# A change to a kernel

A Trainium2 kernel in Tile. Each change is traced through the code before it is run; then its result is given, and at the end why.

## The inputs

From the reference program:

~~~python
D_MODEL = 1024
BATCH = 1
SEQ = 512
DEPTH = 2
N_META = 16
CHUNK = 128
PAD = (-N_META) % CHUNK
RET_HEADS = 4
RET_DK = 48
RET_DV = 96
RET_QK = RET_HEADS * RET_DK
RET_W = RET_HEADS * RET_DV
POOL_WINDOWS = (2, 4, 8, 16)
POOL_GROUP = 64
POOL_W = len(POOL_WINDOWS) * POOL_GROUP
FOX_HEADS = 6
FOX_DH = 64
FOX_W = FOX_HEADS * FOX_DH
D_MIX = RET_W + POOL_W + FOX_W
IN_SPLITS = (RET_QK, RET_QK, RET_W, RET_W, POOL_W, FOX_W, FOX_W, FOX_W, FOX_HEADS)
D_IN = sum(IN_SPLITS)
D_FF = -(-8 * D_MODEL // (3 * 256)) * 256
ROPE_BASE = 10000.0
LN_EPS = 1e-5
NEG_INF = -1e30
ALPHA = (2.0 * DEPTH) ** 0.25
BETA = (8.0 * DEPTH) ** -0.25
kernel_name = 'hymba_style_retention_pool_fox_deepnorm'
_drawn_inputs = setup_inputs
def setup_inputs(seed: int = 0) -> dict:
    key = jax.random.key(seed)
    ks = jax.random.split(key, 20)
    f32 = jnp.float32
    x = jax.random.normal(ks[0], (BATCH, SEQ, D_MODEL), f32)
    meta = jax.random.normal(ks[1], (N_META, D_MODEL), f32)
    ln_emb_g = 1.0 + 0.01 * jax.random.normal(ks[2], (D_MODEL,), f32)
    ln_emb_b = 0.01 * jax.random.normal(ks[3], (D_MODEL,), f32)
    w_in = jax.random.normal(ks[4], (DEPTH, D_MODEL, D_IN), f32) * D_MODEL ** -0.5
    b_f = jax.random.uniform(ks[5], (DEPTH, FOX_HEADS), f32, 1.0, 4.0)
    ret_gn_g = 1.0 + 0.01 * jax.random.normal(ks[6], (DEPTH, RET_W), f32)
    pool_w = jax.random.normal(ks[7], (DEPTH, len(POOL_WINDOWS), POOL_GROUP, POOL_GROUP), f32) * POOL_GROUP ** -0.5
    pool_scale = 1.0 + 0.1 * jax.random.normal(ks[8], (DEPTH, POOL_W), f32)
    w_out = jax.random.normal(ks[9], (DEPTH, D_MIX, D_MODEL), f32) * (D_MIX ** -0.5) * BETA
    ln1_g = 1.0 + 0.01 * jax.random.normal(ks[10], (DEPTH, D_MODEL), f32)
    ln1_b = 0.01 * jax.random.normal(ks[11], (DEPTH, D_MODEL), f32)
    w_ffn1 = jax.random.normal(ks[12], (DEPTH, D_MODEL, D_FF), f32) * D_MODEL ** -0.5
    w_ffn3 = jax.random.normal(ks[13], (DEPTH, D_MODEL, D_FF), f32) * D_MODEL ** -0.5
    w_ffn2 = jax.random.normal(ks[14], (DEPTH, D_FF, D_MODEL), f32) * (D_FF ** -0.5) * BETA
    ln2_g = 1.0 + 0.01 * jax.random.normal(ks[15], (DEPTH, D_MODEL), f32)
    ln2_b = 0.01 * jax.random.normal(ks[16], (DEPTH, D_MODEL), f32)
    return {'x': x, 'meta': meta, 'ln_emb_g': ln_emb_g, 'ln_emb_b': ln_emb_b,
            'w_in': w_in, 'b_f': b_f, 'ret_gn_g': ret_gn_g, 'pool_w': pool_w,
            'pool_scale': pool_scale, 'w_out': w_out, 'ln1_g': ln1_g, 'ln1_b': ln1_b,
            'w_ffn1': w_ffn1, 'w_ffn3': w_ffn3, 'w_ffn2': w_ffn2,
            'ln2_g': ln2_g, 'ln2_b': ln2_b}
def setup_inputs(seed=0):
    import zlib
    import numpy as np
    out = dict(_drawn_inputs(seed))
    spreads = {}
    factors = {'ln_emb_g': 5.024,
     'ln_emb_b': 5.38,
     'ret_gn_g': 8.0,
     'ln1_g': 3.896,
     'ln1_b': 3.778,
     'ln2_g': 3.724,
     'ln2_b': 3.998}
    for name, (base, spread) in spreads.items():
        noise = np.random.default_rng([zlib.crc32(name.encode()), seed]).standard_normal(out[name].shape)
        drawn = base * np.exp(spread * noise) if base else spread * noise
        out[name] = __import__('jax').numpy.asarray(drawn.astype(out[name].dtype))
    for name, factor in factors.items():
        out[name] = (out[name] * factor).astype(out[name].dtype)
    return out
~~~

## The kernel

This version passes the check below. Parts that the changes do not touch are left out, as marked.

~~~python
from contextlib import ExitStack
import numpy as np
import concourse.bass as bass
import concourse.tile as tile
from concourse import mybir
from concourse._compat import with_exitstack
F32 = mybir.dt.float32
F32R = mybir.dt.float32r
BF16 = mybir.dt.bfloat16
AF = mybir.ActivationFunctionType
ALU = mybir.AluOpType
AX = mybir.AxisListType
PSUM = bass.MemoryType.PSUM
P = 128
D = 1024
KD = D // P
SEQ = 512
NM = 16
T = SEQ + NM
DFF = 2816
KF = DFF // P
KH = KF // 2
HEAD = 3
DEPTH = 2
ALPHA = (2.0 * DEPTH) ** 0.25
EPS = 1e-5
NA, NB = 272, 256
CH = [(0, 16), (16, 144), (144, 272), (272, 400), (400, 528)]
N_IN = 21
PV_L = 40
LAG = dict(T=16.0, g2=3.0, y2=2.0, q=1.5, kb=4.25, fb=3.21, q_1=1.5, kb_1=5.0, fb_1=3.45, rot=8.62, vt=2.86, kt=3.84, kv=1.23, kvo=2.5, rs=2.5, ro=6.35, rp=0.69, f=12.8, a=5.62, b=0.77, v0=9.72, k=3.2, s=0.99, p=2.78, pt=1.24, mt=2.77, u=5.1, rm=3.74, pm=3.74, mx=3.25, y=0.8, st=2.25, ap=2.42, g=2.1, ga=8.46, gn=6.42, gt=21.89, gs=0.33, gs2=0.86, gl=2.0, w=10.8, rot_1=10.43, vt_1=1.2, kt_1=6.88, kv_1=0.74, kvo_1=1.6, rs_1=2.81, ro_1=7.28, rp_1=0.48, f_1=11.9, k_1=1.95, s_1=1.7, p_1=2.78, pt_1=1.16, mt_1=2.85, u_1=6.42, rm_1=3.0, pm_1=3.72, mx_1=3.17, y_m0A=0.8, y2_m0A=2.0, st_m0A=3.75, ap_m0A=2.42, y_m0B=1.6, y2_m0B=2.5, st_m0B=2.2, ap_m0B=2.42, y_f0A=0.8, y2_f0A=2.0, st_f0A=3.75, ap_f0A=2.42, y_f0B=1.6, y2_f0B=2.5, st_f0B=3.52, ap_f0B=2.42, y_m1A=0.8, y2_m1A=2.0, st_m1A=3.75, ap_m1A=2.42, y_m1B=1.6, y2_m1B=2.5, st_m1B=2.2, ap_m1B=3.15)
CFG = dict(h0=2, h1=1, h2=0, h3=2, h4=1, h5=2, h6=1, h7=2, g0=2, g1=1, g2=0, g3=0, g4=0, g5=2, g6=2, g7=1, p0=1, p1=0, p2=0, p3=0, p4=0, p5=0, p6=0, p7=0, q0=0, q1=1, q2=0, q3=1, q4=0, q5=1, q6=0, q7=1, pw=2, a3=7, a4=5, e1=7, e2=7, ws=1, wf=0, i0=2, i1=0, i2=0, i3=2, o0=1, o1=1, o2=0, o3=1, o4=1, o5=0, o6=1, o7=1, n0=0, n1=0, n2=1, n3=1, s1=1, s2=0, s3=0, s4=0, s5=1, s6=0, s7=0, t1=1, t2=0, t3=0, t4=1, t5=0, t6=0, t7=0)
# ... lines 33 to 35 left out
class Piece:
    __slots__ = ("fn", "cost", "deps", "prio", "opens", "end")
    def __init__(self, fn, cost, deps, prio):
        self.fn, self.cost, self.deps, self.prio, self.end = fn, cost, deps, prio, None
        self.opens = []
    def holds(self, tag, n, *until):
        self.opens.append((tag, n, until or (self,)))
# ... lines 43 to 46 left out
    def add(self, fn, cost=0.0, deps=(), prio=None):
        self.n += 1
        p = Piece(fn, cost, [d for d in (d if isinstance(d, tuple) else (d, 0.0) for d in deps) if d[0] is not None],
                  (5 if prio is None else prio, self.n))
        self.open.append(p)
        return p
    def fits(self, p):
        for tag, n, _ in p.opens:
# ... lines 55 to 82 left out
def hymba_kernel(ctx: ExitStack, tc: tile.TileContext, d: dict, out: bass.AP):
# ... lines 84 to 86 left out
    xp = ctx.enter_context(tc.tile_pool(name="xp", bufs=1))
    yp = ctx.enter_context(tc.tile_pool(name="yp", bufs=23))
    wp = ctx.enter_context(tc.tile_pool(name="wp", bufs=4))
    rp = ctx.enter_context(tc.tile_pool(name="rp", bufs=3))
    sp = ctx.enter_context(tc.tile_pool(name="sp", bufs=2))
    ps_acc = ctx.enter_context(tc.tile_pool(name="ps_acc", bufs=2, space=PSUM))
    ps_one = ctx.enter_context(tc.tile_pool(name="ps_one", bufs=4, space=PSUM))
    plan = Plan({"acc": 2, "s2": 1, "one": 3, "tmp": 7, "y": 23, "Q": 2})
    late = ctx.enter_context(ExitStack())
    ps_s2 = late.enter_context(tc.tile_pool(name="ps_s2", bufs=1, space=PSUM))
    marks = {}
    def acc():
        return ps_acc.tile([P, 512], F32, tag="acc", name="acc")
    def one():
        return ps_one.tile([P, 512], F32, tag="one", name="one")
    def s2():
        return ps_s2.tile([P, 1024], F32, tag="s2", name="s2")
    def yslot(n=NA):
        return yp.tile([P, NA], F32, tag="y", name="y")[:, :n]
    def sub_lo(eng, lo, full, hi):
        return eng.tensor_tensor(lo, full, hi.bitcast(F32), op=ALU.subtract)
    def cload(name, shape, pool=None):
        t = (pool or const).tile(list(shape), F32, name=f"c_{name}")
        nc.sync.dma_start(t, d[name])
        return t
    chunks = []
    raws, loaded = [], []
    users, wf = {}, {}
    def add_chunks(src, n_total, eng=None):
        ids = []
        for c0 in range(0, n_total, 1024):
            ids.append(len(chunks))
            chunks.append((src[:, c0:min(n_total, c0 + 1024)], min(1024, n_total - c0), eng))
# ... lines 120 to 127 stand in the diff
    split = tuple((c, min(cut, c + (256 if CFG["wf"] else 1024)), nc.vector) for c in range(0, cut, 256 if CFG["wf"] else 1024))
    split += ((cut, 1024, nc.gpsimd),) if cut < 1024 else ()
    def ensure(upto):
        while len(loaded) < len(chunks) and len(loaded) <= upto:
            fetch(len(loaded))
# ... lines 133 to 139 stand in the diff
                for c0, c1, e in eng if type(eng) is tuple else ((0, n, eng),) if eng else split:
# ... lines 141 to 165 stand in the diff
        win_u.append([add_chunks(d["w_in"][l, m], 1024, quarters if l == 0 and m < CFG["pw"] else (None, nc.gpsimd, nc.vector)[CFG[f"i{m}"]] if l and m < 4 else None)
                      for m in range(N_IN)])
        wout_u.append({h: [add_chunks(d["w_out"][l, m], 1024, nc.gpsimd if CFG[f"o{m}"] else nc.vector)
                           for m in range(KD)] for h in "AB"})
        w13_u.append([])
        for fs, cut in ((KH, slice(0, KH * P)), (KF, slice(KH * P, DFF))):
            for f in range(2 * KF)[len(w13_u[l]):2 * fs]:
                w13_u[l].append(add_chunks(d["w13"][l, f], 1024, f"S{1 + f % 2}" if f >= 2 * HEAD else
                                           nc.gpsimd if f < 4 and CFG[f"n{f}"] else nc.vector))
            if l < DEPTH - 1:
                w2_u.append([add_chunks(d["w2a"][m][:, cut], KH * P, nc.vector) for m in (*range(KD), KD - 2)[:8 + (fs == KF)]])
        if l == DEPTH - 1:
            w2_u.append([add_chunks(d["w2b"][k], 1024, nc.vector) for k in range(KF)])
    def mm3(ps, w, j, hi, lo, first, last):
        wh, wl = w[:, 0, j * P:(j + 1) * P], w[:, 1, j * P:(j + 1) * P]
        nc.tensor.matmul(ps, lhsT=wh, rhs=hi, start=first, stop=False)
        nc.tensor.matmul(ps, lhsT=wh, rhs=lo, start=False, stop=False)
        nc.tensor.matmul(ps, lhsT=wl, rhs=hi, start=False, stop=last)
    def unit(u, xs, ks, n, evac, ahead, prio, deps_k, k0=0):
        box = {}
        prev, first = None, None
        q = 2
        for i in range(0, len(ks), q):
            part = ks[i:i + q]
            def fn(i=i, part=part):
                if i == 0:
                    box["ps"] = acc()
                ps = box["ps"][:, :n]
                x = xs()
                for j, k in enumerate(part):
                    c = u[(k - k0) // 8]
                    ensure(c + ahead - (i == 0))
                    mm3(ps, loaded[c], (k - k0) % 8, x[k][0][:, :n] if n == x[k][0].shape[-1] else x[k][0][:, -n:],
                        x[k][1] if n == x[k][1].shape[-1] else x[k][1][:, -n:], i + j == 0, i + j == len(ks) - 1)
                if i + q >= len(ks):
                    evac(ps)
            deps = [dk for k in part for dk in deps_k(k)]
# ... lines 203 to 206 left out
            prev = plan.add(fn, 3 * len(part) * (0.0045 + n / 2400.0), deps, prio)
            first = first or prev
# ... lines 209 to 212 left out
    def stage(units, xs, ks, n_of, evac, deps_k, head=0, halves="AB", ahead=2, prio=9, k0=0):
        done = {}
# ... lines 215 to 233 left out
    xs_ = [xp.tile([P, KD, T], F32R, name=f"x{s}") for s in "hl"]
# ... lines 235 to 239 left out
    def affine_split(y, x, gc, bc, src=None):
# ... lines 241 to 244 left out
    class Norm:
        def __init__(self, half, n, hs, place, alpha=ALPHA):
            self.half, self.n, self.hs, self.seen, self.alpha = half, n, hs, [], alpha
            self.lag = {k: LAG.get(f"{k}_{place}{half}", LAG[k]) for k in ("y", "y2", "st", "ap")}
        def evac(self, m, ps):
            y, i = self.hs[self.half][m], len(self.seen)
            self.seen.append(y)
            if self.alpha == 1.0:
                nc.vector.tensor_tensor(y, y, ps, op=ALU.add)
            else:
                nc.vector.scalar_tensor_tensor(y, y, self.alpha, ps, op0=ALU.mult, op1=ALU.add)
            q = yslot(self.n)
            if i == 1:
                self.s = yslot(self.n)
            if i:
                (nc.gpsimd if CFG[f"s{i}"] else nc.vector).tensor_tensor(self.s, self.seen[0] if i == 1 else self.s, y, op=ALU.add)
            if i == KD - 1:
                nc.vector.tensor_tensor(q, y, y, op=ALU.mult)
            else:
                nc.scalar.activation(out=q, in_=y, func=AF.Square)
            if i == 0:
                self.q = q
            else:
                ins = (nc.gpsimd if CFG[f"t{i}"] else nc.vector).tensor_tensor(self.q, self.q, q, op=ALU.add)
                if i == KD - 1:
                    marks["sums"] = ins
# ... lines 271 to 303 left out
        def finish(self, dones, gcol, bcol, x, prio=2):
            done = dones[-1]
            nb = 3 if self.n == NA else 2
            s0 = plan.add(lambda: self.stats(0), 0.45 + 0.11 * nb, [(done, self.lag["y"])], prio)
            st = plan.add(lambda: self.stats(1), 0.11 * nb, [(done, self.lag["y2"]), s0], prio)
            s0.holds("one", 1, st)
            ap = plan.add(lambda: self.apply(gcol, bcol, x), 0.46, [(st, self.lag["st"])], prio)
            s0.holds("one", 1, ap)
            s0.holds("one", 1)
            st.holds("one", 1)
            st.holds("y", 1, ap)
            dones[0].holds("y", 1, st)
            dones[1].holds("y", 1, s0)
            for p in dones[1:]:
                p.holds("y", 1)
            return [s0, st, ap]
    def whole(x, half, n):
        hs = []
        for hi, lo in x[half]:
            o = hi.shape[-1] - n
            y = yslot(n)
            nc.gpsimd.tensor_tensor(y, hi[:, o:].bitcast(F32), lo[:, o:].bitcast(F32), op=ALU.add)
            hs.append(y)
        return hs
    xin = {}
    def embed_load(ap_, ids):
        for i in ids:
            b = xin[i] = xin["t", i // 3][:, i % 3, :]
            if i == 0:
                nc.sync.dma_start(b[:NM], d["meta"])
            else:
                nc.sync.dma_start(b, d["x"][(i - 1) * P:i * P, :])
    def embed(x):
        ready = {}
        def norm(c):
# ... lines 339 to 345 stand in the diff
            nc.vector.bn_aggr(mv[:np_], st[:np_])
            r = rstd_of(mv[:np_, 1:2], np_, 1, mv[:np_, 0:1] if on_act else None)
            if on_act:
                nc.gpsimd.tensor_tensor(r[:np_, 1:2], r[:np_, 1:2], r[:np_, 0:1], op=ALU.mult)
                marks["norm"] = nc.scalar.activation(out=b[:np_], in_=b[:np_], func=AF.Identity, scale=r[:np_, 0:1],
                                                    bias=r[:np_, 1:2])
            else:
                for j in range(2):
                    nc.vector.tensor_scalar(b[:np_, j * 512:(j + 1) * 512], b[:np_, j * 512:(j + 1) * 512],
                                            mv[:np_, 0:1], r[:np_, 0:1], op0=ALU.subtract, op1=ALU.mult)
        def turn(half, ids, m):
            off = CH[ids[0]][0]
            n = NA if half == "A" else NB
            if m == 0:
                x[half] = x_tiles(half, n)
            tp = one()
            for c in ids:
                s, e = CH[c]
                nc.tensor.transpose(tp[:, s - off:e - off], xin[c][:e - s, m * P:(m + 1) * P], ident[:e - s, :e - s])
            y = yslot(n)
            hi, lo = x[half][m]
            how = CFG["hg"[half == "B"] + str(m)]
            if how == 1:
                nc.scalar.activation(out=y, in_=tp[:, :n], func=AF.Identity, scale=pv[:, m:m + 1],
                                     bias=pv[:, 8 + m:9 + m])
            else:
                nc.vector.tensor_scalar(y, tp[:, :n], pv[:, m:m + 1], pv[:, 8 + m:9 + m], op0=ALU.mult, op1=ALU.add)
            if how:
                his[half, m] = nc.scalar.copy(hi, y)
            else:
                his[half, m] = nc.scalar.activation(out=hi, in_=tp[:, :n], func=AF.Identity, scale=pv[:, m:m + 1],
                                     bias=pv[:, 8 + m:9 + m])
            lows[half, m] = sub_lo(nc.gpsimd if CFG["pq"[half == "B"] + str(m)] else nc.vector, lo, y, hi)
# ... lines 379 to 382 left out
        prev = None
        for c in (0, 1, 2):
            prev = plan.add(lambda c=c: after((lambda: marks["eps"]) if c == 2 else None, norm, c), 0.0, [prev], 0)
        prev = plan.add(lambda: after(lambda: marks["norm"], ensure, 0), 0.0, [prev], 0)
        t = LAG["ga"]
        for half, ids, t, dt in (("A", (0, 1, 2), LAG["ga"], LAG["gs"]), ("B", (3, 4), LAG["gt"], LAG["gs2"])):
            for m in range(KD):
                at_ = plan.add(lambda: None, 0.0, [], 0)
                prev = ready[half, m] = plan.add(lambda half=half, ids=ids, m=m: turn(half, ids, m), 0.47,
                                                 [(at_, t + dt * m), prev], 1)
                if half == "A" and m in (CFG["e1"], CFG["e2"]):
                    prev = plan.add(lambda m=m: after(lambda: his["A", m], ensure, 1 + (m == CFG["e2"])), 0.0, [prev], 1)
            if half == "A":
                for c in (3, 4):
                    at_ = plan.add(lambda: None, 0.0, [], 0)
                    prev = plan.add(lambda c=c: after(lambda: lows["A", CFG[f"a{c}"]], norm, c), 0.0, [(at_, LAG["gn"]), prev], 1)
# ... lines 399 to 411 left out
    def mixing(l, x, ready, ap_):
        def lag(k):
            return LAG.get(f"{k}_{l}", LAG[k])
        last = l == DEPTH - 1
# ... lines 416 to 454 left out
        state = [ap_.tile([P, 2, 192], F32, tag=f"state{i}", name=f"state{i}") for i in range(2)]
# ... lines 456 to 464 left out
        def evac(key, half, ps):
            kind, i = key
            n = ps.shape[-1]
            s = h0[half] + (NA - n if half == "A" else 0)
            e = s + n
            if kind == "rot":
                raw = yslot(n)
                nc.scalar.copy(raw, ps)
                if i == "qA":
                    nc.vector.tensor_scalar(fl[:, s:e], ps[0:6], pv[0:6, c_bf:c_bf + 1], None, op0=ALU.add)
                sw = yslot(n)
                for a in range(4):
                    b = a ^ 1
                    nc.sync.dma_start(sw[32 * b:32 * b + 32], raw[32 * a:32 * a + 32])
                nc.gpsimd.tensor_tensor(raw, raw, C["r"][:, 0, s:e], op=ALU.mult)
                nc.vector.tensor_tensor(sw, sw, C["r"][:, 1, s:e], op=ALU.mult)
                nc.vector.tensor_tensor(qk[i][:, s:e], raw, sw, op=ALU.add)
            elif kind == "kf":
                if i == 2 and half == "A":
                    kb.append(ap_.tile([66, 2, T], F32R, tag="rcs", name="kb2"))
                for j in range(2):
                    r, o = 64 * j, 64 - 64 * j
                    hi = ka[r:r + 64, 2 * i + j, s:e]
                    nc.scalar.copy(hi, ps[r:r + 64])
                    sub_lo(nc.vector, ka[o:o + 64, 2 * i + j, s:e], ps[r:r + 64], hi)
                    nc.sync.dma_start(kb[i][0:64, j, s:e].bitcast(F32), hi.bitcast(F32))
            elif kind == "qf":
                nc.scalar.activation(out=qf[:, 2 * i, s:e], in_=ps[0:64], func=AF.Copy, scale=0.125)
                nc.vector.tensor_scalar(qf[:, 2 * i + 1, s:e], ps[64:128], 0.125, None, op0=ALU.mult)
            elif kind in ("vf", "vr"):
                v = vraw[kind, i, half] = yslot(n)
                (nc.scalar.copy if i % 2 else nc.vector.tensor_copy)(v, ps)
            elif kind == "u":
                (nc.scalar.copy if half == "A" else nc.vector.tensor_copy)(pu[i][:, NM + s:NM + e], ps)
            elif kind == "g":
                t = gate[half, i] = yslot(n)
                nc.scalar.activation(out=t, in_=ps, func=AF.Tanh, scale=0.5)
                nc.vector.scalar_tensor_tensor(t, t, 1.0, ps, op0=ALU.add, op1=ALU.mult)
        def v_turn(kind, c):
            cs, ce = CH[c]
# ... lines 505 to 540 left out
        def mix_write(c, src):
            half, o = mix_half(c, qoff)
            nt = CH[c][1] - CH[c][0]
            hi, lo = (t[:, :, o:o + nt] for t in mix[half, "f"])
            nc.scalar.copy(hi, src)
            sub_lo(nc.vector, lo, src, hi)
        def fox_q(c, i, slot):
            cs, ce = CH[c]
# ... lines 549 to 643 left out
        def ret_kv(c):
# ... lines 645 to 651 left out
            for j in range(2):
                for h in range(2):
# ... lines 654 to 658 left out
                    else:
                        nc.vector.scalar_tensor_tensor(dst, old[p0:p0 + 64, j, c0:c0 + 96], C["dec"][p0:p0 + 64, j:j + 1],
                                                       src, op0=ALU.mult, op1=ALU.add)
        def ret_score(c):
            cs, ce = CH[c]
# ... lines 664 to 678 left out
        def ret_out(c):
# ... lines 680 to 687 left out
            for h in range(4):
                nc.tensor.matmul(o[:n, 96 * h:96 * (h + 1)], lhsT=pt[:n, h % 2, h // 2, :n],
                                 rhs=vt["vr"][:n, c, 96 * h:96 * (h + 1)], start=(c == 0 and h == 0), stop=True,
                                 skip_group_check=True)
            st = sp.tile([P, 4, 6], F32, tag="gst", name="gst")
# ... lines 693 to 704 left out
        def ret_turn(c):
            cs, ce = CH[c]
# ... lines 707 to 713 left out
        def ret_mix(half):
            n = nq[half]
            s = qoff if half == "A" else NA
            for m in range(3):
                t = gate[half, m]
                hi, lo = mix[half, m]
# ... lines 720 to 723 left out
        def pool_sums(m):
# ... lines 725 to 734 left out
            for (p0, src), ww in zip(((0, b), (64, c)), ((2, 4), (8, 16))[m]):
                w, src = a[p0:p0 + 64], src[p0:p0 + 64]
# ... lines 737 to 742 left out
        def pool_mix(half):
            n = nq[half]
            s = NM + (qoff if half == "A" else NA)
            for m in range(2):
                ps = one()
                nc.tensor.matmul(ps[:, :n], lhsT=C["pw"][:, m, :], rhs=pu[m][:, s:s + n], start=True, stop=True)
                hi, lo = mix[half, 3 + m]
# ... lines 750 to 758 left out
        add = plan.add
# ... lines 760 to 791 left out
        fo = add(forget, 0.0, both(("rot", "qA")), 4)
# ... lines 793 to 800 left out
        def queries(c, i):
            slot = len(qps) % 2
# ... lines 803 to 805 left out
        if 0 in qch:
            prev = None
            for i in range(3):
# ... lines 809 to 811 left out
                first, prev = prev and first or a, a
# ... lines 813 to 839 left out
        hs = {}
        om = add(lambda: (hs.update({h: whole(x, h, nq[h]) for h in "AB"}), open_mix()), 0.0, w_end, 5)
        us_ = {m: add(lambda m=m: pool_sums(m), 0.0, both(("u", m)), 5) for m in range(2)}
        for m in range(2):
            us_[m].holds("tmp", 2)
        mready = {}
        for half in "AB":
            cs = [c for c in qch if hf[c] == half]
            pm = add(lambda half=half: pool_mix(half), 1.0, [(us_[0], lag("u")), (us_[1], lag("u")), om], 5)
            rm = add(lambda half=half: ret_mix(half), 0.0, [ret[c] for c in cs] + both(("g", 0), ("g", 1), ("g", 2)) + [om], 5)
            for i in range(3):
                U[("g", i), half].holds("y", 1, rm)
            for k in range(KD):
                mready[half, k] = ((rm, lag("rm") + 1.0 * k) if k < 3 else (pm, lag("pm")) if k < 5
                                   else (mixes[cs[-1]], lag("mx")))
            mready[half, "f"] = [(mixes[c], lag("mx")) for c in cs]
        xn, nready, keep = {}, {}, {}
        ks = [5, 6, 7, 3, 4, 0, 1, 2]
        prevw = w_end
        for half in "AB":
            norm = Norm(half, nq[half], hs, f"m{l}")
            done = stage(list(zip(wout_u[l][half], range(KD))), lambda h: [mix[h, k] for k in range(KD)], ks,
                         lambda h, key: nq[h], lambda m, half, ps, norm=norm: norm.evac(m, ps),
                         lambda h, key, k: [mready[h, k]] + mready[h, "f"] + list(prevw), halves=half)
            prevw = [done[KD - 1, half]]
            ap = norm.finish([done[m, half] for m in range(KD)], base, base + 8, xn)
            keep[half] = [Piece(None, 0.0, [], 0) for _ in range(2)]
            for p in keep[half]:
                om.holds("y", KD // 2, p)
            for k in range(KD):
                nready[half, k] = (ap[-1], norm.lag["ap"] + 0.85 * k)
        plan.run(ap)
        return xn, nready, hs, keep
# ... lines 873 to 955 stand in the diff
        def evac(key, half, ps):
            f, w = key
            n = ps.shape[-1]
            if w == 0:
                s = sa[half, f] = slot(n)
                nc.scalar.activation(out=s, in_=ps, func=AF.Silu)
            else:
                s = sa.pop((half, f))
                put(f, half, s, ps)
        us = list(zip(w13_u[l], [(f, w) for f in range(HEAD) for w in range(2)]))
        return us, evac
    def ffn_mid(l, x, ready, n_of, gp, hs, keep):
# ... lines 968 to 986 stand in the diff
        room(range(KH))
        us, evac = ffn_hidden(l, yslot, put)
        done = stage(us, lambda half: x[half], list(range(KD)), lambda h, key: n_of[h], evac,
                     lambda half, key, k: [ready[half, k]], head=4)
# ... lines 991 to 997 stand in the diff
        norm = {h: Norm(h, n_of[h], hs, f"f{l}", 1.0) for h in "AB"}
        def evac2(m, half, ps):
            y = hs[half][m]
            nc.vector.scalar_tensor_tensor(y, y, ALPHA, ps, op0=ALU.mult, op1=ALU.add)
# ... lines 1002 to 1008 stand in the diff
            for part, halves in ((us[:6], "AB"), (us[6:7], "A"), (us[7:8], "AB"), (us[8:], "B")) if i else ((us, "AB"),):
# ... lines 1010 to 1016 stand in the diff
            ap = norm[half].finish([dn[m, half] for m in (range(KD) if half == "A" else (0, 1, 2, 3, 4, 5, 7, 6))], base + 16, base + 24, xn)
            ap.append(plan.add(lambda half=half: free(keep[half]), 0.0, [ap[-1]], 0))
            for k in range(KD):
                nready[half, k] = (ap[-2], norm[half].lag["ap"] + 0.85 * k)
        plan.run(ap)
# ... lines 1022 to 1042 stand in the diff
            for j in range(4):
                nc.tensor.transpose(tp[:, j * P:(j + 1) * P], hw[half][4 * q + j][:, b * P:(b + 1) * P], ident)
            for j in range(2):
                t = ht[b + 2 * (half == "B"), 2 * q + j] = yslot(256)
                nc.scalar.activation(out=t, in_=tp[:, 256 * j:256 * (j + 1)], func=AF.Copy, scale=ALPHA)
        w0_end = plan.add(lambda: None, 0.0, [last[KF - 1]], 9)
        for i, half in enumerate("AB"):
            w0 = plan.add(lambda: None, 0.0, [last[5 + 6 * i]], 5)
            p = w0
            for q in range(2):
                for b in range(2):
                    p = plan.add(lambda half=half, b=b, q=q: turn(half, b, q), 0.46, [p, (w0, 0.0 if b + q == 0 else LAG["w"])], 5)
                    p.holds("y", 2, w0_end)
                plan.add(lambda half=half, q=q: free(keep[half][q:q + 1]), 0.0, [p], 0)
        plan.run()
        late.close()
        ps_end = late.enter_context(tc.tile_pool(name="ps_end", bufs=2, space=PSUM))
        banks = [one(), one(), one(), one()]
        banks += [ps_end.tile([P, 512], F32, tag="end", name="end") for _ in range(2)]
# ... lines 1062 to 1075 stand in the diff
        def part(b, k, q, first, last_, c0=0, c1=512):
            hi, lo = (t[:, b * P:(b + 1) * P] for t in gt[k])
            ps = banks[2 * b + q][:, c0:c1]
            wh, wl = (loaded[w2_u[-1][k][0]][:, i, 512 * q + c0:512 * q + c1] for i in range(2))
            nc.tensor.matmul(ps, lhsT=hi, rhs=wh, start=first, stop=False)
            nc.tensor.matmul(ps, lhsT=hi, rhs=wl, start=False, stop=False)
            nc.tensor.matmul(ps, lhsT=lo, rhs=wh, start=False, stop=last_)
        for k in range(3):
            split(k)
        KT = 4
        for k in range(KF - KT):
            ensure(w2_u[-1][k][0] + 2)
            split(k + 3)
            for b in range(4):
                for q in range(2):
                    part(b, k, q, k == 0, False)
        ensure(len(chunks))
        split(KF - 1)
        gb = []
# ... lines 1095 to 1101 stand in the diff
                part(b, k, q, False, k == KF - 1, 0, 256 if cut else 512)
            for j in range(2):
                t = ht[b, 2 * q + j]
                nc.vector.tensor_tensor(t, t, banks[2 * b + q][:, 256 * j:256 * (j + 1)], op=ALU.add)
                if cut and j == 1:
                    rest = one()
                    for k in range(KF - KT, KF):
                        w = loaded[w2_u[-1][k][0]]
                        hi, lo = (t[:, 3 * P:4 * P] for t in gt[k])
                        for i, (x_, v) in enumerate(((hi, 0), (hi, 1), (lo, 0))):
                            nc.tensor.matmul(rest[:, :256], lhsT=x_, rhs=w[:, v, 768:1024],
                                             start=(k == KF - KT and i == 0), stop=(k == KF - 1 and i == 2))
                    nc.vector.tensor_tensor(t, t, rest[:, :256], op=ALU.add)
                nc.vector.bn_stats(st[:, 2 * q + j, :], t)
        def apply(b, mv, r):
            for j in range(4):
                t, c = ht[b, j], slice(256 * j, 256 * (j + 1))
                o = fo[j // 2][:, 256 * (j % 2):256 * (j % 2 + 1)] if b == 3 else t
                if b == 2 and j == 0:
                    nc.scalar.activation(out=t, in_=t, func=AF.Identity, scale=r[:, 0:1], bias=r[:, 1:2])
                    nc.gpsimd.tensor_tensor(t, t, gb[0][:, c], op=ALU.mult)
                else:
                    nc.vector.scalar_tensor_tensor(t, t, mv[:, 0:1], gb[0][:, c], op0=ALU.subtract, op1=ALU.mult)
                    if b < 3 or j < 2:
# ... lines 1126 to 1128 left out
                else:
                    nc.vector.scalar_tensor_tensor(o, t, r[:, 0:1], gb[1][:, c], op0=ALU.mult, op1=ALU.add)
                if b < 3:
                    nc.sync.dma_start(out[b * P:(b + 1) * P, c], t)
                elif j != 2:
                    nc.sync.dma_start(out[b * P:, 512:] if j == 3 else out[b * P:, c], fo[1] if j == 3 else o)
        late_ = None
        for b in range(4):
            st = sp.tile([P, 4, 6], F32, tag="gst", name="fst")
# ... lines 1138 to 1149 left out
    with tc.tile_pool(name="at0", bufs=1) as ap_:
# ... lines 1151 to 1167 left out
        ready = {k: (p, LAG["gl"]) for k, p in rd.items()}
# ... lines 1169 to 1171 left out
        x, ready, hs, keep = mixing(0, x, ready, ap_)
    with tc.tile_pool(name="g0", bufs=1) as gp:
        x, ready = ffn_mid(0, x, ready, full, gp, hs, keep)
    with tc.tile_pool(name="at1", bufs=1) as ap_:
        load_consts(1, ap_)
        x, ready, hs, keep = mixing(1, x, ready, ap_)
    with tc.tile_pool(name="g1", bufs=1) as gp:
# ... lines 1179 to 1235 left out
def _layout(inp):
# ... lines 1237 to 1250 left out
    def put(c, v):
# ... lines 1252 to 1285 left out
~~~

## The check

Each version is built for the chip and then run in the instruction-level simulator with its race detector on. The run must end, and the outputs must be finite and agree with the reference within bounds. A version can fail by a data race, a semaphore race, a deadlock, NaN or inf, wrong values, a read of memory that it has not written, or a refusal by the build. The simulator fills memory that was never written with NaN and refuses most reads of bytes that still belong to an earlier tile. Tile gives a tile its slot at its first write; tiles of one tag take their slots in the order in which the code first writes them, while other ready work may be reordered; a deadlock over slots is found when the kernel is built. The race detector takes semaphore waits and drains, with what follows from them, as order. Queue order serves between TensorE's matmuls and transposes, except in the row-tile case below; on another engine it does not order a compute instruction's write after an earlier compute instruction's read, whatever the distance. It also counts as data races, when nothing orders them, two engines on one PSUM bank and 32-partition quadrant, reads included; two matmuls from different row tiles of one tiling mode into one bank and quadrant; and two Pool instructions in which different Q7 cores both read or both write the same 16 partitions, the cores being counted from each operand's start partition. A wait on an engine's compute instruction covers its earlier compute instructions. Most reads of SBUF or PSUM bytes last written under another tensor's name are refused, padding included.

## Change 1, to the kernel above

~~~diff
--- before.py
+++ after.py
@@ -120,8 +120,9 @@
         return ids
     def fetch(upto):
         while len(raws) < min(len(chunks), upto + 1):
-            src, n, _ = chunks[len(raws)]
-            raw = rp.tile([P, 1024], F32, tag="raw", name="raw")
+            src, n, eng = chunks[len(raws)]
+            raw = (wf["pool"].tile([P, 1024], F32, tag="raw1", name="raw", bufs=1) if eng == "S1" else
+                   rp.tile([P, 1024], F32, tag="raw", name="raw"))
             marks["raw"] = nc.sync.dma_start(raw[:, :n], src)
             raws.append(raw)
     cut = 1024 - 256 * CFG["ws"]
@@ -133,7 +134,8 @@
             raw, (_, n, eng) = raws[len(loaded)], chunks[len(loaded)]
             w = wp.tile([P, 2, 1024], F32R, tag="w", name="w")
             if eng == "S2":
-                loaded.append(sums_of(raws[len(loaded) - 1], raw, loaded[-1], w))
+                c = len(loaded)
+                loaded.append(sums_of(raws[c - 1], raw, loaded[-1], w, chunks[c - 1][0], chunks[c][0]))
                 continue
             nc.scalar.copy(w[:, 0, :n], raw[:, :n])
             if eng != "S1":
@@ -141,25 +143,29 @@
                     with tc.issue_after(marks["sums"].ins) if "sums" in marks and e is nc.vector else ExitStack():
                         sub_lo(e, w[:, 1, c0:c1], raw[:, c0:c1], w[:, 0, c0:c1])
             loaded.append(w)
-    def sums_of(a1, a2, w1, w2):
+    def sums_of(a1, a2, w1, w2, src1, src2):
         a, b = slice(0, 512), slice(512, 1024)
-        raw = {i: wf["pool"].tile([P, 512], F32, tag="sr", name="sr", bufs=3) for i in (2, 1, 4)}
-        s = {i: wf["pool"].tile([P, 2, 512], F32R, tag="S", name="S", bufs=4) for i in (2, 1, 4)}
+        r1 = wf["pool"].tile([P, 512], F32, tag="s1", name="s1", bufs=2)
+        nc.sync.dma_start(r1, src2[:, a])
+        nc.gpsimd.dma_start(r1, src2[:, b], accum_op=ALU.add)
+        nc.gpsimd.dma_start(a2[:, a], src1[:, a], accum_op=ALU.add)
+        r2, r4 = (wf["pool"].tile([P, 512], F32, tag="sr", name="sr", bufs=2) for i in range(2))
+        s1, s2 = (wf["pool"].tile([P, 2, 512], F32R, tag="S", name="S", bufs=3) for i in range(2))
+        s4 = wf["pool"].tile([P, 2, 512], F32R, tag="S4", name="S4", bufs=2)
         v = nc.vector
-        v.tensor_tensor(raw[1], a2[:, a], a2[:, b], op=ALU.add)
-        v.tensor_tensor(raw[2], raw[1], a1[:, a], op=ALU.add)
-        v.tensor_tensor(raw[4], raw[2], a1[:, b], op=ALU.add)
-        v.tensor_tensor(a2[:, a], a2[:, a], a1[:, a], op=ALU.add)
-        for i in (2, 1):
-            nc.scalar.copy(s[i][:, 0], raw[i])
+        sub_lo(v, w1[:, 1, a], a1[:, a], w1[:, 0, a])
+        nc.scalar.copy(s1[:, 0], r1)
+        v.tensor_tensor(r2, r1, a1[:, a], op=ALU.add)
+        sub_lo(v, s1[:, 1], r1, s1[:, 0])
+        nc.scalar.copy(s2[:, 0], r2)
+        v.tensor_tensor(r4, r2, a1[:, b], op=ALU.add)
+        sub_lo(v, s2[:, 1], r2, s2[:, 0])
         nc.scalar.copy(w2[:, 0], a2)
-        nc.scalar.copy(s[4][:, 0], raw[4])
-        sub_lo(v, w1[:, 1], a1, w1[:, 0])
-        for i in (2, 1):
-            sub_lo(v, s[i][:, 1], raw[i], s[i][:, 0])
+        sub_lo(v, w1[:, 1, b], a1[:, b], w1[:, 0, b])
         sub_lo(v, w2[:, 1], a2, w2[:, 0])
-        sub_lo(nc.gpsimd, s[4][:, 1], raw[4], s[4][:, 0])
-        return dict(A11=w1[:, :, a], A12=w1[:, :, b], s1=s[1], s2=s[2], s3=w2[:, :, a], A22=w2[:, :, b], s4=s[4])
+        nc.scalar.copy(s4[:, 0], r4)
+        sub_lo(v, s4[:, 1], r4, s4[:, 0])
+        return dict(A11=w1[:, :, a], A12=w1[:, :, b], s1=s1, s2=s2, s3=w2[:, :, a], A22=w2[:, :, b], s4=s4)
     quarters = tuple((c, c + 256, nc.gpsimd) for c in range(0, 1024, 256))
     win_u, wout_u, w13_u, w2_u = [], [], [], []
     for l in range(DEPTH):
@@ -339,7 +345,7 @@
             np_ = CH[c][1] - CH[c][0]
             b = xin[c]
             on_act = c in (0, 1, 3)
-            st = sp.tile([P, 2, 6], F32, tag="est", name="est")
+            st = sp.tile([P, 4, 6], F32, tag="gst", name="est")
             mv = sp.tile([P, 2], F32, tag="emv", name="emv")
             for j in range(2):
                 nc.vector.bn_stats(st[:np_, j, :], b[:np_, j * 512:(j + 1) * 512])
@@ -873,83 +879,106 @@
     def free(ps):
         for p in ps:
             p.end = plan.t
-    def factors(k, n, hs, Th, Tl):
+    def factors(k, n, hs, o, Th, Tl):
         def second(k):
             a, b = hs["A"][k], hs["B"][k]
             w = a.shape[-1] - n
             return ([(a[:, n:], 0, w)] if w else []) + [(b[:, :n - w], w, n)]
-        b11, b21, o = hs["A"][k][:, :n], hs["A"][k + 4][:, :n], [yslot(n) for _ in range(4)]
+        b11, b21, t = hs["A"][k][:, :n], hs["A"][k + 4][:, :n], [yslot(n) for _ in range(4)]
         v = nc.vector
         for p, c0, c1 in second(k):
-            v.tensor_tensor(o[1][:, c0:c1], b11[:, c0:c1], p, op=ALU.subtract)
+            v.tensor_tensor(t[0][:, c0:c1], b11[:, c0:c1], p, op=ALU.subtract)
         for p, c0, c1 in second(k + 4):
-            v.scalar_tensor_tensor(o[0][:, c0:c1], o[1][:, c0:c1], -1.0, p, op0=ALU.mult, op1=ALU.subtract)
+            v.scalar_tensor_tensor(t[1][:, c0:c1], t[0][:, c0:c1], -1.0, p, op0=ALU.mult, op1=ALU.subtract)
         for (p, c0, c1), (q, _, _) in zip(second(k), second(k + 4)):
-            v.tensor_tensor(o[2][:, c0:c1], q, p, op=ALU.subtract)
-        v.scalar_tensor_tensor(o[3], o[0], -1.0, b21, op0=ALU.mult, op1=ALU.subtract)
-        for i in range(4):
-            nc.scalar.copy(Th[:, k, i], o[i])
-            sub_lo(v if i % 2 else nc.gpsimd, Tl[:, k, i], o[i], Th[:, k, i])
-    PRODUCTS = (("A11", "B11", 0), ("s2", "T2", 1), ("s1", "T1", 2), ("s3", "T3", 1), ("A12", "B21", 0), ("A22", "T4", 1),
-                ("s4", "B22", 2))
+            v.tensor_tensor(t[2][:, c0:c1], q, p, op=ALU.subtract)
+        v.scalar_tensor_tensor(t[3], t[1], -1.0, b21, op0=ALU.mult, op1=ALU.subtract)
+        for i in range(3):
+            nc.scalar.copy(Th[:, k, i], t[i])
+            sub_lo(v, Tl[:, k, i], t[i], Th[:, k, i])
+        def fourth():
+            hi, lo = (x[:, k, o + n:o + 2 * n] for x in xs_)
+            nc.scalar.copy(hi, t[3])
+            sub_lo(v, lo, t[3], hi)
+        return fourth
+    def sums_of_x(n, hs, o, Th, Tl, units, ready):
+        later = {}
+        def make(k):
+            later[k] = factors(k, n, hs, o, Th, Tl)
+        ps = [plan.add(lambda k=k: make(k), 0.0, [units[k], ready], 5) for k in range(4)]
+        end = plan.add(lambda: [later[k]() for k in range(4)], 0.0, ps + [units[-1]], 5)
+        for p in ps:
+            p.holds("y", 1, end)
+        ps[0].holds("y", 2, ps[-1])
+        return [(ps[-1], LAG["T"]), end]
+    PRODUCTS = dict(P1=("A11", "B11", 0), P5=("s1", "T1", 1), P6=("s2", "T2", 0), P7=("s3", "T3", 0), P2=("A12", "B21", 2),
+                    P4=("A22", "T4", 0), P3=("s4", "B22", 1))
     def fast(l, fs, o, n, Th, Tl, slot, home, gated, deps, prev):
         x = {}
         for j, nm in enumerate(("B11", "B22")):
             x[nm] = [tuple(t[:, k + 4 * j, o + n * j:o + n * (j + 1)] for t in xs_) for k in range(4)]
         x["B21"] = [tuple(t[:, k + 4, o:o + n] for t in xs_) for k in range(4)]
-        for j, nm in enumerate(("T2", "T1", "T3", "T4")):
-            x[nm] = [(Th[:, k, j], Tl[:, k, j]) for k in range(4)]
-        last = {}
+        x["T4"] = [tuple(t[:, k, o + n:o + 2 * n] for t in xs_) for k in range(4)]
+        for j in range(3):
+            x[f"T{j + 1}"] = [(Th[:, k, j], Tl[:, k, j]) for k in range(4)]
+        last, pieces = {}, {}
         v = nc.vector
+        state = {f: {} for f in fs}
+        def evac(f, pn):
+            t = state[f]
+            a, c, e = (t[j][:, :n] if j in t else None for j in range(3))
+            if pn == "P1":
+                t["p1"], t["u3"] = home(f)
+                nc.scalar.copy(t["p1"], a)
+            elif pn == "P6":
+                t["u2"] = slot(n)
+                nc.scalar.copy(t["u2"], a)
+            elif pn == "P2":
+                v.tensor_tensor(t["p1"], t["p1"], e, op=ALU.add)
+                nc.scalar.activation(out=t["p1"], in_=t["p1"], func=AF.Silu)
+            elif pn == "P7":
+                nc.scalar.copy(t["u3"], a)
+                v.tensor_tensor(t["u3"], t["u3"], c, op=ALU.add)
+            elif pn == "P4":
+                v.scalar_tensor_tensor(t["p1"], t["p1"], -1.0, a, op0=ALU.mult, op1=ALU.mult)
+                gated(f, 0, t["p1"])
+            elif pn == "P3":
+                v.tensor_tensor(t["u2"], t["u2"], c, op=ALU.add)
+                nc.scalar.activation(out=t["u2"], in_=t["u2"], func=AF.Silu)
+                v.scalar_tensor_tensor(t["u3"], t["u2"], -1.0, t["u3"], op0=ALU.mult, op1=ALU.mult)
+                gated(f, 1, t["u3"])
+        seq = []
         for f in fs:
+            seq += [(f, "P1"), (f, "P5"), (f - 1, "P4"), (f, "P6")]
+            seq += [(f, "P2"), (f - 1, "P3"), (f, "P7")] if f < fs[-1] else [(f - 1, "P3"), (f, "P7"), (f, "P2"), (f, "P4"), (f, "P3")]
+        seq = [q for q in seq if q[0] in fs]
+        for f, pn in seq:
+            wn, xn_, j = PRODUCTS[pn]
             cs = [w13_u[l][2 * f + i][0] for i in range(2)]
-            bank, t = {}, {}
-            first = None
-            def evac(i, f=f, bank=bank, t=t):
-                a, b, c = (bank[j][:, :n] if j in bank else None for j in range(3))
-                if i == 0:
-                    t["p1"], t["u3"] = home(f)
-                    nc.scalar.copy(t["p1"], a)
-                elif i == 1:
-                    t["u2"] = slot(n)
-                    v.tensor_tensor(t["u2"], t["p1"], b, op=ALU.add)
-                elif i == 3:
-                    u = t["u3"]
-                    v.tensor_tensor(u, t["p1"], b, op=ALU.add)
-                    v.tensor_tensor(u, u, c, op=ALU.add)
-                elif i == 4:
-                    t["s"] = slot(n)
-                    nc.scalar.activation(out=t["s"], in_=a, func=AF.Silu)
-                elif i == 5:
-                    v.tensor_tensor(t["p1"], t["p1"], b, op=ALU.add)
-                    gated(f, 0, t["s"], t["p1"])
-                elif i == 6:
-                    v.tensor_tensor(t["u2"], t["u2"], c, op=ALU.add)
-                    nc.scalar.activation(out=t["u2"], in_=t["u2"], func=AF.Silu)
-                    gated(f, 1, t["u2"], t["u3"])
-            for i, (wn, xn_, j) in enumerate(PRODUCTS):
-                def fn(i=i, wn=wn, xn_=xn_, j=j, cs=cs, bank=bank, evac=evac):
-                    fresh = j not in bank
-                    if fresh:
-                        bank[j] = one() if j else acc()
-                    ensure(cs[1] + (i > 0) + (i > 1))
-                    ps = bank[j][:, :n]
-                    wh, wl = (loaded[cs[1]][wn][:, j] for j in range(2))
-                    for k in range(4):
-                        hi, lo = x[xn_][k]
-                        w = slice(k * P, (k + 1) * P)
-                        for q, (a, b) in enumerate(((wh, hi), (wh, lo), (wl, hi))):
-                            nc.tensor.matmul(ps, lhsT=a[:, w], rhs=b, start=fresh and k == 0 and q == 0,
-                                             stop=k == 3 and q == 2, skip_group_check=True)
-                    evac(i)
-                ds = [prev] + [p for c in cs for p in users.get(c - 4, [])] + (list(deps) if f == fs[0] else [])
-                prev = plan.add(fn, 12 * (0.0045 + n / 2400.0), ds, 9)
-                for c in cs:
-                    users.setdefault(c, []).append(prev)
-                first = first or prev
-            first.holds("acc", 1, prev)
-            first.holds("one", 2, prev)
-            last[f] = prev
+            def fn(f=f, pn=pn, wn=wn, xn_=xn_, j=j, cs=cs):
+                fresh = j not in state[f]
+                if fresh:
+                    state[f][j] = one() if j else acc()
+                if pn in ("P6", "P2"):
+                    ensure(cs[1] + 1 + (pn == "P2"))
+                ps = state[f][j][:, :n]
+                wh, wl = (loaded[cs[1]][wn][:, i] for i in range(2))
+                for k in range(4):
+                    hi, lo = x[xn_][k]
+                    w = slice(k * P, (k + 1) * P)
+                    for q, (a, b) in enumerate(((wh, hi), (wh, lo), (wl, hi))):
+                        nc.tensor.matmul(ps, lhsT=a[:, w], rhs=b, start=fresh and k == 0 and q == 0,
+                                         stop=k == 3 and q == 2, skip_group_check=True)
+                evac(f, pn)
+            ds = [prev] + [p for c in cs for p in users.get(c - 4, [])] + (list(deps) if f == fs[0] else [])
+            prev = pieces[f, pn] = plan.add(fn, 12 * (0.0045 + n / 2400.0), ds, 9)
+            for c in cs:
+                users.setdefault(c, []).append(prev)
+        for f in fs:
+            pieces[f, "P1"].holds("acc", 1, pieces[f, "P4"])
+            pieces[f, "P5"].holds("one", 1, pieces[f, "P3"])
+            pieces[f, "P2"].holds("one", 1)
+            last[f] = pieces[f, "P3"]
         return last
     def ffn_hidden(l, slot, put):
         sa = {}
@@ -968,19 +997,18 @@
         base = 16 + l * PV_L
         N = T // 2
         wf["pool"] = gp
-        Th = gp.tile([P, 4, 4, N], F32R, name="Th")
-        Tl = gp.tile([P, 4, 4, N], F32R, name="Tl")
+        Th = gp.tile([P, 4, 3, N], F32R, name="Th")
+        Tl = gp.tile([P, 4, 3, N], F32R, name="Tl")
         gt = {}
         def split(f, c0, c1, t):
             hi, lo = (g[:, c0:c1] for g in gt[f])
             nc.scalar.copy(hi, t)
-            sub_lo(nc.gpsimd if f >= HEAD else nc.vector, lo, t, hi)
+            sub_lo(nc.vector, lo, t, hi)
         def put(f, half, s, ps):
             nc.vector.tensor_tensor(s, s, ps, op=ALU.mult)
             split(f, *((0, NA) if half == "A" else (NA, T)), s)
-        def gated(f, j, s, u):
-            nc.vector.scalar_tensor_tensor(u, s, -1.0, u, op0=ALU.mult, op1=ALU.mult)
-            split(f, N * j, N * (j + 1), u)
+        def gated(f, j, g):
+            split(f, N * j, N * (j + 1), g)
         def room(fs):
             for f in fs:
                 gt[f] = [gp.tile([P, T], F32R, tag=f"g{f % KH}{s}", name=f"g{f}{s}") for s in "hl"]
@@ -991,7 +1019,7 @@
         for f in range(HEAD):
             for h in "AB":
                 done[(f, 0), h].holds("y", 1, done[(f, 1), h])
-        sums = [plan.add(lambda k=k: factors(k, N, hs, Th, Tl), 0.0, [ready["A", KD - 1][0], ready["B", KD - 1][0]], 5) for k in range(4)]
+        deps = sums_of_x(N, hs, 0, Th, Tl, [done[u, "B"] for _, u in us], ready["B", KD - 1][0])
         gdone = {f: [(done[(f, 1), h], LAG["g"]) for h in "AB"] for f in range(HEAD)}
         prev = done[us[-1][1], "B"]
         dn = {}
@@ -1002,7 +1030,7 @@
         for i, fs in enumerate((range(KH), range(KH, KF))):
             if i:
                 prev = plan.add(lambda: room(range(KH, KF)), 0.0, end, 9)
-            last = fast(l, fs[0 if i else HEAD:], 0, N, Th, Tl, yslot, lambda f: (yslot(N), yslot(N)), gated, [(sums[-1], LAG["T"])], prev)
+            last = fast(l, fs[0 if i else HEAD:], 0, N, Th, Tl, yslot, lambda f: (yslot(N), yslot(N)), gated, deps, prev)
             gdone.update({f: [(p, LAG["g2"])] for f, p in last.items()})
             end = [last[fs[-1]]]
             us = list(zip(w2_u[i], (*range(KD), KD - 2)))
@@ -1010,7 +1038,7 @@
                 dn.update(stage(part, lambda half, fs=fs: {f: tuple(g[:, :NA] if half == "A" else g[:, NA:] for g in gt[f]) for f in fs},
                                 list(fs), lambda h, key: n_of[h],
                                 lambda m, half, ps, i=i: norm[half].evac(m, ps) if i else evac2(m, half, ps),
-                                lambda half, key, k, end=end: gdone[k] + end, halves=halves, ahead=1, k0=fs[0]))
+                                lambda half, key, k, end=end: gdone[k] + end, halves=halves, ahead=1 if i else 2, k0=fs[0]))
             end = [dn[us[-1][1], h] for h in "AB"]
         xn, nready = {}, {}
         for half in "AB":
@@ -1022,21 +1050,20 @@
         return xn, nready
     def ffn_last(l, x, ready, gp, hw, keep):
         wf["pool"] = gp
-        Th = gp.tile([P, 4, 4, NB], F32R, tag="Th", name="Th")
-        Tl = gp.tile([P, 4, 4, NB], F32R, tag="Tl", name="Tl")
+        Th = gp.tile([P, 4, 3, NB], F32R, tag="Th", name="Th")
+        Tl = gp.tile([P, 4, 3, NB], F32R, tag="Tl", name="Tl")
         g = [gp.tile([P, 2 * NB], F32, name=f"g{f}") for f in range(KF)]
-        def sa(n):
-            return gp.tile([P, NB], F32, tag="sa", name="sa", bufs=4)
         def put(f, half, s, ps):
             c = NB * (half == "B")
             nc.vector.tensor_tensor(g[f][:, c:c + NB], s, ps, op=ALU.mult)
-        def gated(f, j, s, u):
-            nc.vector.scalar_tensor_tensor(u, s, -1.0, u, op0=ALU.mult, op1=ALU.mult)
-        us, evac = ffn_hidden(l, sa, put)
+        us, evac = ffn_hidden(l, yslot, put)
         done = stage(us, lambda half: x[half], list(range(KD)), lambda h, key: NB, evac,
                      lambda half, key, k: [ready[half, k]], head=4)
-        sums = [plan.add(lambda k=k: factors(k, NB, hw, Th, Tl), 0.0, [ready["A", KD - 1][0], ready["B", KD - 1][0]], 5) for k in range(4)]
-        last = fast(l, range(HEAD, KF), NM, NB, Th, Tl, sa, lambda f: (g[f][:, :NB], g[f][:, NB:]), gated, [(sums[-1], LAG["T"])], done[us[-1][1], "B"])
+        for f in range(HEAD):
+            for h in "AB":
+                done[(f, 0), h].holds("y", 1, done[(f, 1), h])
+        deps = sums_of_x(NB, hw, NM, Th, Tl, [done[u, "B"] for _, u in us], ready["B", KD - 1][0])
+        last = fast(l, range(HEAD, KF), NM, NB, Th, Tl, yslot, lambda f: (g[f][:, :NB], g[f][:, NB:]), lambda f, j, g: None, deps, done[us[-1][1], "B"])
         ht = {}
         def turn(half, b, q):
             tp = one()
@@ -1062,14 +1089,14 @@
         banks += [acc(), acc()]
         gt, spare = [], []
         def split(k):
-            if k < 4:
-                t = gp.tile([P, 2, 512], F32R, tag="S", name="gs", bufs=4)
+            if k < 3:
+                t = gp.tile([P, 2, 512], F32R, tag="S", name="gs", bufs=3)
             else:
-                if k == 4:
+                if k == 3:
                     for x_ in "hl":
-                        t = gp.tile([P, 4, 2, 512], F32R, tag=f"T{x_}", name=f"gT{x_}")
-                        spare.extend(t[:, i] for i in range(4))
-                t = spare[(k - 4) % 8]
+                        t = gp.tile([P, 3, 2, 512], F32R, tag=f"T{x_}", name=f"gT{x_}")
+                        spare.extend(t[:, i] for i in range(3))
+                t = spare[(k - 3) % 6]
             nc.scalar.copy(t[:, 0], g[k])
             sub_lo(nc.vector, t[:, 1], g[k], t[:, 0])
             gt.append((t[:, 0], t[:, 1]))
@@ -1095,7 +1122,7 @@
         for j in range(2):
             gb.append(rp.tile([P, D], F32, tag="raw", name="gb"))
             nc.sync.dma_start(gb[j], d["gb"][:, j, :])
-        fo = [gp.tile([P, 512], F32, tag="sr", name="fo", bufs=3) for _ in range(2)]
+        fo = [gp.tile([P, 512], F32, tag="sr", name="fo", bufs=2) for _ in range(2)]
         def sums(b, st, q):
             cut = (b, q) == (3, 1)
             for k in range(KF - KT, KF):
~~~

### Trace

1. Hunks in order.
 - `fetch`: chunks marked "S1" get a raw tile from `wf["pool"]`, tag `raw1`, bufs=1; the others stay in `rp`.
 - `ensure`: `sums_of` also receives the two DRAM sources.
 - `sums_of`: tags `s1` (2), `sr` (2), `S` (3), `S4` (2); two adds become accumulating DMAs from gpsimd.
 - `embed.norm`: `st` goes from `[P, 2, 6]` tag `est` to `[P, 4, 6]` tag `gst`.
 - `factors`, `sums_of_x`, `PRODUCTS`, `fast`: T4 is stored in `xs_`; products are reordered across neighbouring f; banks are `acc`, `one`, `one`.
 - `ffn_mid`: `Th`/`Tl` have 3 planes, `gated` is simpler, `ahead` is 2 for the first half.
 - `ffn_last`: `sa` gives way to `yslot`; `split` uses 3 `S` tiles and 6 spares; `fo` has bufs=2.

2. Who loads the S chunks before `fast` reads them? P1 and P5 read `loaded[cs[1]]` without calling `ensure`. For f=3 the chunks are 6 and 7 of w13. The last plain unit is chunk 5, and its later pieces call `ensure(c + ahead - (i == 0))` = 5+2 = 7. So both are loaded. For f=11 in `ffn_mid` the preceding stage is w2a with two chunks per unit (1408 columns). The last unit's second chunk has i=8 and 10, so `ensure(c1+2)` loads 22 and 23; `ahead=1 if i else 2` supplies exactly this. A middle trip: P6(f) loads the S1 chunk of f+1, and P2(f) the S2 chunk. Closed.

3. Are the accumulating DMAs legal and ordered? `nc.gpsimd.dma_start(r1, src2[:, b], accum_op=ALU.add)` follows `nc.sync.dma_start(r1, src2[:, a])`. The Trainium skill, on DMA engines, permits accumulation only when issued from GpSimd, and warns that an accumulate beside another access of the same bytes needs the earlier DMA's semaphore. Both name the tile r1, so Tile tracks the write after write and places that wait. For `a2[:, a]` the earlier write is the raw DMA through the same tile; the later readers are `nc.scalar.copy(w2[:, 0], a2)` and its `sub_lo`. The values are A21+A22 for s1, then s2 = s1+A11, s4 = s2+A12 and s3 = A21+A11, as in the old code. Closed.

4. Do the weight slots cycle? At P2(f), `w2(f+1)` takes the slot of `w2(f-1)`, whose last reader P4(f-1) is emitted earlier. `s1(f+1)` has the third S slot and `s2(f+1)` follows P5(f). `s4(f+1)` must wait for P3(f-1), which comes right after P2(f). P3(f-1) needs only s4(f-1), bank 1 and B22, none of which depends on s4(f+1); other ready work may pass. No cycle is visible.

5. Is the algebra kept? Old results: C11=P1+P2, C21=P1+P6+P7+P4, C12=P1+P6+P5+P3, C22=P1+P6+P7+P5. New bank 0 collects P1, P6, P7, P4 in that order for each f; bank 1 collects P5, P3; bank 2 is P2. At P7 the bank-1 term is P5 alone, because P3(f) is issued in f+1, or after P7 for the last f. `u3` is C22, `u2` at P3 is C12, and P4 multiplies by bank 0, which is C21. `t[0]`, `t[1]`, `t[2]` are old `o[1]`, `o[0]`, `o[2]`, and are named T1, T2, T3. The algebra agrees.

6. Do PSUM slots suffice? `acc`: P1(f+1) comes before P4(f), so two are live, and two exist. `one`: bank 1 of f and f+1 plus the transient P2 bank gives 3; the pool has 4, which leaves one for `turn`. Closed.

7. Does T4 overwrite a live x? `fourth` writes `xs_[:, k, o+n:o+2n]` for k<4, the B12 block; no product names B12. Plain units read it, and `end` waits on `units[-1]`, the piece that `fast` also follows. The stage's own order is partly left out, so its halves' order is not proved here. The y slots: 16 hs + 4 held T4 leave 3 for the units; in `ffn_last` 16 + 4 turned + 2 `u2` = 22 of 23. Closed apart from the omitted lines.

8. The embedding statistics. The new line is `st = sp.tile([P, 4, 6], F32, tag="gst", name="est")`. The writer is `for j in range(2): nc.vector.bn_stats(st[:np_, j, :], ...)`, which fills rows j=0 and j=1. Does any line slice the reader down to those two rows? The hunk covers lines 339 to 345, and the next printed, unchanged line is `nc.vector.bn_aggr(mv[:np_], st[:np_])`. `st[:np_]` now has shape `[np_, 4, 6]`, so the aggregate reads j=2 and j=3 too, 12 floats per partition. In the old shape the same expression covered exactly the two written rows.

9. Could those 12 floats have been written by somebody? First trip, c=0: np_=16, and 24 floats are read per partition on partitions 0..15 with 12 written. The other `gst` users are `ret_out` and the final `sums`, whose tiles come far later than the first norm, and bytes written under another tile's name would be refused anyway. No memset of `st` stands in the hunk. For c=1 and c=2 (np_=128) the same holds. No schedule fills those rows, since no instruction writes them.

10. The consequence: memory never written is NaN, so `mv`, then `rstd_of`, then `b` would carry NaN into every later stage. The first event is the uninitialised read itself, in the first embedding norm, before any matmul of the layers.

11. The remaining places: `split` in the tail uses 3 `S` tiles for k<3 and 6 spares for (k-3)%6; lookahead is 3 and the last four k are kept, k=18..21, whose indices are 3, 4, 5, 0, all distinct. `fo` with bufs=2 makes two tiles. Nothing further.

12. Weighing: the reordered Strassen products, the accumulating DMAs and the slot rotation hold as printed. The widened `st` with an unsliced `bn_aggr` is certain on every schedule and is met first. Forecast: the check stops on a read of memory that was never written; the nearest alternative is the same fault reported as NaN.

Verdict before the run: it reads memory that it has not written, or goes out of bounds (chance of passing: 3 in 100).

### Result

The version read memory that it had not written, or went out of bounds.

~~~text
RuntimeError: Attempt to read data for sbuf tensor est_148 (id: 43) accessed memory that's partially uninitialized
~~~

## Trying a fix

Step 9 of the trace found this fault: `est_148` in the message is the tile named `est`, whose aggregate reads 24 floats per partition with 12 written. The repair can confine `bn_aggr` to the two written rows. Slicing that reader keeps the shared `gst` shape.

~~~diff
--- before.py
+++ after.py
@@ -350,5 +350,5 @@
             for j in range(2):
                 nc.vector.bn_stats(st[:np_, j, :], b[:np_, j * 512:(j + 1) * 512])
-            nc.vector.bn_aggr(mv[:np_], st[:np_])
+            nc.vector.bn_aggr(mv[:np_], st[:np_, :2])
             r = rstd_of(mv[:np_, 1:2], np_, 1, mv[:np_, 0:1] if on_act else None)
             if on_act:
~~~

The aggregate again receives two rows of six, all written by the `bn_stats` loop under the same tile name, and the statistics are the old ones. The patch adds no tile and no space. The risk is a second fault that the first one hid, since the run stopped in the embedding: the accumulating DMAs have not been exercised. Passing is more likely than not. Chance of passing: 72 in 100.

The patched version passed the check.

The run confirms that two rows are all the embedding norm needs, and that nothing else in the change fails the check; the patched version was not run on a chip. The patch cures the fault, adds no order and gives up no part of the change: the `gst` tag stays shared. The accumulating DMAs, the slot counts and the reordered products were run only together.

## Why change 1 failed

The rule, from the check, is that most reads of memory which the version has not written are refused, `bn_aggr`'s among them. Before the change the `[P, 2, 6]` shape protected the unsliced `st[:np_]`, because the whole tile was what the loop filled. A chip would be harmed too (not run): by the code, `bn_aggr` would fold whatever lay in rows 2 and 3 into the mean and variance, and the embedding norm would be wrong.

The trace in hindsight. The forecast was right. Step 8 decided it by setting the two-trip writer beside the unsliced reader, and step 9 ruled out any other writer. Step 7 has one incomplete count: "16 hs + 4 held T4 leave 3 for the units". `ps[0].holds("y", 2, ps[-1])` reserves two more of the 23 up to `ps[-1]`, so with three T4 held before `ps[-1]` the plan leaves 2; the 3 is right only after that. Step 7 also rested partly on left-out lines of `stage`. The patched version keeps the other printed lines of the change, so its pass settles, in the simulator, the doubts over the T4 overwrite and the reordered products. The trace named no second fault, and none appeared.

To carry over. When a tile is enlarged to share a tag with a bigger one, check every whole-tile read of it, such as `st[:np_]`, against the rows its writers really fill.
